# A change to a kernel

A Trainium2 kernel in raw Bass. Each change is traced through the code before it is run; then its result is given, and at the end why.

## The inputs

From the reference program:

~~~python
D_MODEL = 1024
BATCH = 1
SEQ = 256
DEPTH = 1
POOL_WIDTH = D_MODEL // 2
POOL_WINDOWS = (2, 4, 8, 16)
POOL_GROUPS = len(POOL_WINDOWS)
POOL_GROUP_DIM = POOL_WIDTH // POOL_GROUPS
HEAD_DIM = 64
ATTN_WIDTH = D_MODEL - POOL_WIDTH
ATTN_HEADS = ATTN_WIDTH // HEAD_DIM
MIX_WIDTH = POOL_WIDTH + ATTN_WIDTH
MOBA_BLOCK = 256
MOBA_TOPK = 3
Q_CHUNK = 128
ROPE_THETA = 10000.0
MEM_LEN = 256
XATTN_HEADS = 4
XATTN_HEAD_DIM = D_MODEL // XATTN_HEADS
D_FF = 2816
CONV_WIDTH = 3
EPS = 1e-6
GRID_W = 64
CTX_LEN = 256
N_HEADS = 6
QK_NOPE_DIM = 128
QK_ROPE_DIM = 64
V_HEAD_DIM = 128
Q_LORA_RANK = 384
KV_LORA_RANK = 256
MLA_WIDTH = N_HEADS * V_HEAD_DIM
FOURIER_GROUPS = 4
FOURIER_GROUP_DIM = 64
FOURIER_WIDTH = FOURIER_GROUPS * FOURIER_GROUP_DIM
MIX_WIDTH_2 = MLA_WIDTH + FOURIER_WIDTH
IN_PROJ_WIDTH = FOURIER_WIDTH + Q_LORA_RANK + KV_LORA_RANK + QK_ROPE_DIM
ROPE_BASE = 10000.0
Q_BLOCK = 128
N_EXPERTS = 32
TOP_K = 4
D_FF_2 = 1024
SWIGLU_LIMIT = 7.0
RMS_EPS = 1e-6
def setup_inputs(seed=0):
    out = dict(first_inputs(seed))
    for name, value in second_inputs(seed + 1).items():
        if name != "x":
            out[name + "_2"] = value
    return out
def setup_inputs(seed=0):
    import zlib
    import numpy as np
    out = dict(_drawn_inputs(seed))
    spreads = {}
    factors = {'q_norm_g': 2.785,
     'norm_xattn_g': 3.32,
     'xq_norm_g': 3.2,
     'conv_b': 4.195,
     'b_mod_2': 2.775,
     'norm_attn_pre_2': 3.139,
     'norm_attn_post_2': 3.244,
     'norm_ffn_post_2': 5.172,
     'norm_q_lat_2': 7.01,
     'norm_kv_lat_2': 5.187,
     'b_router_2': 3.148,
     'b_gate_2': 8.0,
     'b_up_2': 8.0,
     'b_down_2': 8.0}
    for name, (base, spread) in spreads.items():
        noise = np.random.default_rng([zlib.crc32(name.encode()), seed]).standard_normal(out[name].shape)
        drawn = base * np.exp(spread * noise) if base else spread * noise
        out[name] = __import__('jax').numpy.asarray(drawn.astype(out[name].dtype))
    for name, factor in factors.items():
        out[name] = (out[name] * factor).astype(out[name].dtype)
    return out
~~~

## The kernel

This version passes the check below. Parts that the changes do not touch are left out, as marked.

~~~python
import concourse.bass as bass
import numpy as np
from concourse import mybir
from contextlib import ExitStack
D, T, P = 1024, 256, 128
DC = D // P
RING = 12
TILES = 16
HEADS, HEAD = 8, 64
XHEADS, XHEAD = 4, 256
FF = 2816
FF_CHUNKS = FF // P
# ... lines 13 to 135 left out
GAIN_N = PARAM["mix_g"][1]
assert PARAM["mix_g"][0] == 0
def build_program(nc, input_in, mem_in, ctx_in, front_w, gate_w, up_w, down_w, table_in,
# ... lines 139 to 141 left out
    ACT, ALU, AX = mybir.ActivationFunctionType, mybir.AluOpType, mybir.AxisListType
    MUL, ADD, SUB = ALU.mult, ALU.add, ALU.subtract
    stack = ExitStack()
    with stack:
# ... lines 146 to 152 left out
        X = first[:, GAIN_N:GAIN_N + DC * T].rearrange("p (c t) -> p c t", c=DC)
        par = first[:, DC * T:]
        H = sb("normed", [P, DC, T])
# ... lines 156 to 169 left out
        stats = sb("stats", [P, 96])
# ... lines 171 to 215 left out
        XTOK = X[:, :, :].rearrange("p (t a) n -> p t (a n)", t=2)
# ... lines 217 to 274 left out
        bank = [stack.enter_context(nc.psum_tensor(f"bank{i}", [P, 512], F32)) for i in range(8)]
# ... lines 276 to 285 left out
        cross_bank = bank[4:8]
# ... lines 287 to 314 left out
        s_wide_h = sem("wide_normed_ready")
# ... lines 316 to 319 left out
        s_dve = sem("dve_step")
# ... lines 321 to 338 left out
        s_ff_sums = sem("ff_sums_done")
# ... lines 340 to 408 left out
        def normed_chunk(eng, stage, c):
            eng.wait_ge(s_wide_h, WIDE_NORMED.index(stage) * DC + c + 1)
# ... lines 411 to 691 left out
        def _(pe):
# ... lines 693 to 785 left out
            for w in "qk":
                for j in range(2):
                    project(f"{w}{j}", (FIRST_CHUNK[w] + j) * TILES, DC, h_of,
                            ready=(lambda k: normed_chunk(pe, "x", k)) if (w, j) == ("q", 0) else None)
# ... lines 790 to 885 left out
            for j in range(4):
                if j:
                    quartered(f"xq{j}")
                else:
                    project("xq0", FIRST_CHUNK["xq"] * TILES, DC, h_of, ready=lambda k: normed_chunk(pe, "xn", k))
# ... lines 891 to 899 left out
            def cross_scores(h):
                normed_stage(pe, "kx1")
                read(pe, f"xq{h}")
                for t in range(2):
                    for c in range(2):
                        mm = pe.matmul(cross_bank[h][:, t * T:(t + 1) * T],
# ... lines 906 to 1016 left out
            ff_up_matmuls(1, ff_up(1, slot, here, True), lambda k: normed_chunk(pe, "f", k))
# ... lines 1018 to 1129 left out
            def residual_rows(j):
                t, half = divmod(j, 2)
                o = begin(f"xt{j}")
                for c in range(4):
                    mm = pe.transpose(o[:, c * P:(c + 1) * P], X[:, 4 * half + c, t * P:(t + 1) * P], ident)
# ... lines 1135 to 1159 left out
            residual_rows(2)
            residual_rows(3)
            latent_attend(LHEADS - 1)
            read(pe, "fw")
            def mix_product(o, of, w, ks=range(4)):
                for k in ks:
                    mm = pe.matmul(o[:, :], of[:, k, :], w(k), start=(k == 0), stop=(k == 3))
                return mm
            def mix_tile(k_half, half):
                return lambda k: tile((FIRST_CHUNK["w2o"] + 2 * half + k_half) * TILES + 4 * k, 4)
            def mix_sum(w):
                return lambda k: w[:, k * 512:(k + 1) * 512]
            def mix_sums_here(n):
                pe.wait_ge(s_quarter, QUARTER_SUMS["mix_w"] + n)
            def turn_rows(t):
                for half in range(2):
                    pe.wait_ge(s_xnew, 2 * t + half + 1)
                    o = begin(f"yt{2 * t + half}")
                    for c in range(4):
                        at = (4 * half + c) * P
                        mm = pe.transpose(o[:, c * P:(c + 1) * P], XTOK[:, t, at:at + P], ident)
                    end(mm)
            def router_product(t):
                pe.wait_ge(s_rg, 1)
                for c in range(DC):
                    if c % 4 == 0:
                        read(pe, f"yt{2 * t + c // 4}")
                    q = c % 4
                    mm = pe.matmul(logits_of[t][32 * q:32 * (q + 1), :], router_g[:, c, :],
                                   YT[t][:, c * P:(c + 1) * P], start=(c < 4), stop=(c >= 4))
                mm.then_inc(s_lg, 1)
            def turn_logits(t):
                pe.wait_ge(s_lge, t + 1)
                pe.matmul(turned_of[t], logits_e[:, t * P:(t + 1) * P], const("fold"),
                          start=True, stop=True).then_inc(s_lt, 1)
            for k in range(4):
                read(pe, f"ao{k}")
            end(mix_product(begin("w2o0"), mix_of(0, 0), mix_tile(0, 0)))
            pe.wait_ge(s_in["wr"], 32)
            for c in range(DC):
                q = c % 4
                mm = pe.matmul(shift_at[32 * q:32 * (q + 1), :], router_w[:, c, :], mod[:, 3 * DC + c, :],
                               start=(c < 4), stop=(c >= 4))
            mm.then_inc(s_shift, 1)
            for k in range(4, LHEADS):
                read(pe, f"ao{k}")
            end(mix_product(begin("w2o1"), mix_of(1, 0), mix_tile(1, 0)))
            mix_sums_here(1)
            end(mix_product(begin("w2o2"), mix_s[0], mix_sum(mix_t1)))
            mix_sums_here(2)
            end(mix_product(begin("w2o3"), mix_s[1], mix_tile(0, 0)))
            pe.wait_ge(s_shift_w, 1)
            pe.matmul(shift_row_at, shift_wide, const("fold"), start=True, stop=True).then_inc(s_shift, 1)
            end(mix_product(begin("w2o4"), mix_s[3], mix_tile(1, 1)))
            mix_sums_here(3)
            end(mix_product(begin("w2o5"), mix_s[2], mix_tile(0, 1)))
            turn_rows(0)
            mix_sums_here(4)
            o = begin("w2o6")
            last = mix_of(1, 1), mix_sum(mix_t4)
            mix_product(o, *last, range(0, 2))
            router_product(0)
            mix_product(o, *last, range(2, 3))
            turn_logits(0)
            end(mix_product(o, *last, range(3, 4)))
            def gather_half(t, half):
                to = (bank_down, bank_turn)[half]
                for c in range(4):
                    at = (4 * half + c) * P
                    mm = pe.matmul(to[:, c * P:(c + 1) * P], XTOK[:, t, at:at + P], PICK[:, t, :],
                                   start=(t == 0 and c == 0), stop=(t == 1), skip_group_check=True)
                return mm
            keep_warm(8, slot_bank("gt"))
            turn_rows(1)
            pe.wait_ge(s_choice, 1)
            pe.matmul(rank_of_half[0], const("before"), picked[:, 0, :], start=True,
                      stop=True).then_inc(s_rk, 1)
            keep_warm(2, slot_bank("gt"))
            router_product(1)
            keep_warm(1, slot_bank("gt"))
# ... lines 1240 to 1252 stand in the diff
                for t in range(2):
                    for q in range(4):
                        mm = pe.matmul(o[32 * q:32 * (q + 1), t * P:(t + 1) * P], gates[:, t, :], ident,
                                       start=True, stop=True)
                end(mm)
            def sum_base():
                for name in ("w2o6", "yt2", "yt3", "gt"):
                    read(pe, name)
                pe.wait_ge(s_in["moe_tables"], 16)
                for part in range(2):
                    if part:
                        pe.wait_ge(s_base, 4)
                    for t in range(2):
                        for half in range(2):
                            q = 2 * half + part
                            of = slice(32 * q, 32 * (q + 1))
                            mm = pe.matmul(total[2 * t + half][:, part * T:(part + 1) * T],
                                           gates_t[of, t * P:(t + 1) * P], b_down[of, :],
                                           start=(part == 0), stop=True, skip_group_check=True)
                            if part == 0:
                                mm.then_inc(s_base, 1)
            def gather(g, bank_read):
                pe.wait_ge(s_picked, g + 1)
                for half, to in enumerate((bank_down, bank_gate)):
                    if half == 1:
                        bank_read()
                    for c in range(4):
                        for t in range(2):
                            at = (4 * half + c) * P
                            mm = pe.matmul(to[:, c * P:(c + 1) * P], XTOK[:, t, at:at + P],
                                           PICK[:, t, :], start=(t == 0), stop=(t == 1))
                    mm.then_inc(s_gath, 1)
            def in_ring(r, moved=None):
                slot = (r + FIRST_SLOT) % RING
                here = 16 * (r // RING + 1)
                if moved is None and r in (RING, RING + 2):
                    pe.wait_ge(refill_here[(r - RING) // 2], 16)
                elif moved is None and r in SINGLY:
                    pe.wait_ge(expert_here[slot + 1], 16)
                else:
                    pe.wait_ge(expert_here[slot - slot % 2], here if moved is None else moved + here)
                return ring[:, slot, :]
            def expert_product(to, tokens, chunks, first, turns):
                for c in chunks:
                    at = first + c
                    if turns is None and at in SINGLES:
                        pe.wait_ge(single_here[SINGLES.index(at)], 16)
                        weights = single_slab[SINGLES.index(at)]
                    elif turns is None and at in STASHED:
                        pe.wait_ge(stash_here[at - STASHED.start], 16)
                        weights = stash[at - STASHED.start]
                    elif turns is None and at in LATE:
                        pe.wait_ge(late_here[at - LATE.start], 16)
                        weights = late_slab[at - LATE.start]
                    elif turns is None:
                        weights = in_ring(ring_turn(at))
                    else:
                        weights = in_ring(at, turns * 16)
                    for i in range(2):
                        k = 2 * c + i
                        for half in range(2):
                            mm = pe.matmul(to[half * SLOTS:(half + 1) * SLOTS, :], tokens(k),
                                           weights[:, half * D + i * HALF:half * D + (i + 1) * HALF],
                                           start=(k == 0), stop=(k == DC - 1))
                    mm.then_inc(s_chunk, 1)
            def member(m):
                return lambda k: XS[:, k, m * SLOTS:(m + 1) * SLOTS]
            def activated(b):
                def operand(k):
                    at = (2 * (k % 4) + k // 4) * SLOTS
                    return expert_act[b][:, at:at + SLOTS]
                return operand
            def turn_blocks(of, done):
                for j in range(4):
                    mm = pe.transpose(bank_turn[:, j * P:(j + 1) * P], of[:, j * P:(j + 1) * P], ident)
                mm.then_inc(done, 1)
            def turn_weights():
                for t in range(2):
                    mm = pe.transpose(bank_gate[:, t * P:(t + 1) * P], PICKG[:, t, :], ident)
                mm.then_inc(s_gt, 1)
# ... lines 1333 to 1405 left out
            for half in range(2):
                gather_half(1, half).then_inc(s_gath, 1)
# ... lines 1408 to 1544 left out
        def _(act):
            n_act, n_sq = [0], [0]
            def step(ins):
                ins.then_inc(s_act, 1)
                n_act[0] += 1
                act.wait_ge(s_act, n_act[0])
# ... lines 1551 to 1554 left out
            def wide_squares(pair_ready, of=lambda j: X[:, 2 * j:2 * j + 2, :], to=SQ):
# ... lines 1556 to 1558 left out
            def gained_squares(ready, to, gain, done):
                for j in range(4):
                    ready(j)
                    for c in (2 * j, 2 * j + 1):
                        act.activation(to[:, c, :], X[:, c, :], ACT.Copy, scale=param(gain, c)).then_inc(done, 1)
                    act.activation(SQ[:, 2 * j:2 * j + 2, :], X[:, 2 * j:2 * j + 2, :], ACT.Square)\
# ... lines 1565 to 1578 left out
            def load_table(function):
                act.activation(stats[:, 80:81], eps[:, 0:1], function)
# ... lines 1581 to 1625 left out
            def exps(ranges, unit, at, in_, scale):
                act.wait_ge(s_max, unit + 1)
                for i, (a, b) in enumerate(ranges):
                    ins = act.activation(PR[:, at, a:b], in_[:, a:b], ACT.Exp,
                                         bias=stats[:, 2 * (unit % 8) + i:2 * (unit % 8) + i + 1],
                                         scale=scale,
                                         accum_out=stats[:, 32 + 2 * (unit % 8) + i:
# ... lines 1633 to 1667 left out
            def cross_exps(h):
                unit = HEADS + h
                act.wait_ge(s_max, unit + 1)
                for t in range(2):
                    at = 2 * (unit % 8) + t
                    ins = act.activation(PR[:, h, t * T:(t + 1) * T], cross_bank[h][:, t * T:(t + 1) * T],
                                         ACT.Exp, bias=stats[:, at:at + 1],
                                         scale=q_scale[:, 2 * h + t:2 * h + t + 1],
                                         accum_out=stats[:, 32 + at:33 + at])
# ... lines 1677 to 1823 left out
            def row_squares(of, at, half):
                return act.activation(junk[half], of, ACT.Square,
                                      accum_out=stats[:, at + half:at + half + 1])
# ... lines 1827 to 1829 left out
            def mean_base(at, base):
                step(act.activation(stats[:, base:base + 1], stats[:, at:at + 1], ACT.Identity,
                                    bias=eps[:, 0:1], scale=1.0 / D))
            def mean_root(at, base, to, done):
                act.activation(stats[:, to:to + 1], stats[:, at:at + 1], ACT.Sqrt,
                               bias=stats[:, base:base + 1], scale=1.0 / D).then_inc(done, 1)
# ... lines 1836 to 1868 left out
            for t in range(2):
                act.activation(top_x[:, t, 0:4], top_v[:, t, 0:4], ACT.Exp, bias=stats[:, 64 + t:65 + t],
                               scale=1.0, accum_out=stats[:, 66 + t:67 + t]).then_inc(s_gate_v, 1)
# ... lines 1872 to 1931 left out
            def out_squares(t, half):
                act.activation(up_n, total[2 * t + half][:, :], ACT.Square,
                               accum_out=stats[:, 70 + 2 * t + half:71 + 2 * t + half]).then_inc(s_out_sq, 1)
# ... lines 1935 to 1944 left out
        def _(dve):
            n_dve, n_h, n_soft, n_rot = [0], [0], [0], [0]
            def step(ins, to=s_dve, n=n_dve):
                ins.then_inc(to, 1)
                n[0] += 1
                dve.wait_ge(to, n[0])
# ... lines 1951 to 1957 left out
            def norm_residual(gain, rstd):
                for c in range(DC):
                    dve.scalar_tensor_tensor(out=H[:, c, :], in0=X[:, c, :], scalar=param(gain, c),
# ... lines 1961 to 2012 left out
            for j in range(4):
                dve.wait_ge(s_in[f"x{j // 2}"], 16)
                for c in (2 * j, 2 * j + 1):
                    dve.tensor_scalar(KX[:, c, :], X[:, c, :], param("mix_g", c), None, MUL)\
# ... lines 2017 to 2094 left out
            def normalise(ranges, unit, at):
                s = stats[:, 32 + 2 * (unit % 8):34 + 2 * (unit % 8)]
# ... lines 2097 to 2103 left out
            def causal_max(h):
# ... lines 2105 to 2109 left out
                dve.tensor_reduce(stats[:, 2 * h:2 * h + 1], p[:, 0:P], AX.X, ALU.max, negate=True)
                step(dve.tensor_reduce(stats[:, 2 * h + 1:2 * h + 2], p[:, P:3 * P], AX.X, ALU.max,
                                       negate=True), s_max, n_max)
# ... lines 2113 to 2134 left out
                dve.tensor_tensor(t2, b11, t1, SUB).then_inc(s_quarter, 1)
                dve.wait_ge(s_quarter, QUARTER_SUMS[name] + 3)
                dve.tensor_tensor(t4, b10, t2, SUB).then_inc(s_quarter, 1)
            def quarter_inputs(stage, ready):
                s1, s2, s3, s4 = quarter_a[stage]
                a = lambda k_half, t: quarter_of(stage, k_half, t)
                ready()
                dve.tensor_tensor(s1, a(0, 1), a(1, 1), ADD).then_inc(s_quarter, 1)
                dve.tensor_tensor(s3, a(0, 0), a(0, 1), SUB).then_inc(s_quarter, 1)
                dve.wait_ge(s_quarter, QUARTER_SUMS[stage] + 1)
                dve.tensor_tensor(s2, s1, a(0, 0), SUB).then_inc(s_quarter, 1)
                dve.wait_ge(s_quarter, QUARTER_SUMS[stage] + 3)
                dve.tensor_tensor(s4, a(1, 0), s2, SUB).then_inc(s_quarter, 1)
            def two(ap):
                return ap.rearrange("p (c n) -> p c n", c=2)
            def quarters_added(name):
                j, work = int(name[2]), quarter_work[name[:2]]
                x = wide(X, 2 * j)
                one, six, both = work[:, 0:P], work[:, P:2 * P], work[:, 2 * P:4 * P]
                o = slot_bank(name + "a")
                full(dve, name + "a")
                step(dve.tensor_copy(one, o[:, 0:P]), s_merge, n_merge)
                dve.tensor_tensor(x[:, 0:P], o[:, 0:P], x[:, 0:P], ADD)
                step(dve.tensor_tensor(six, o[:, P:2 * P], one, ADD), s_merge, n_merge)
                dve.tensor_tensor(two(both), two(o[:, 2 * P:4 * P]), over(six, 2), ADD)
                evac(dve, dve.tensor_tensor(x[:, 3 * P:4 * P], o[:, 3 * P:4 * P], x[:, 3 * P:4 * P], ADD), name + "a")
                dve.tensor_tensor(x[:, P:3 * P], both, x[:, P:3 * P], ADD)
                step(dve.tensor_tensor(x[:, 3 * P:4 * P], both[:, 0:P], x[:, 3 * P:4 * P], ADD), s_merge, n_merge)
                full(dve, name)
                evac(dve, dve.tensor_tensor(x[:, 0:3 * P], slot_bank(name)[:, 0:3 * P], x[:, 0:3 * P], ADD), name)
            def quarters_out(name, of):
                six, o = quarter_work[quarter_stage(name)][:, 0:P], slot_bank(name + "a")
                full(dve, name + "a")
                step(dve.tensor_copy(of[:, 0:P], o[:, 0:P]), s_merge, n_merge)
                step(dve.tensor_tensor(six, o[:, P:2 * P], of[:, 0:P], ADD), s_merge, n_merge)
                step(dve.tensor_tensor(two(of[:, P:3 * P]), two(o[:, 2 * P:4 * P]), over(six, 2), ADD), s_merge, n_merge)
                evac(dve, dve.tensor_tensor(of[:, 3 * P:4 * P], o[:, 3 * P:4 * P], of[:, P:2 * P], ADD), name + "a")
                full(dve, name)
                evac(dve, dve.tensor_tensor(of[:, 0:3 * P], slot_bank(name)[:, 0:3 * P], of[:, 0:3 * P], ADD), name)
            def added(name):
                j = int(name[2])
                full(dve, name)
                evac(dve, dve.tensor_tensor(X[:, 2 * j:2 * j + 2, :], pair(slot_bank(name)),
                                            X[:, 2 * j:2 * j + 2, :], ADD), name)
            quarter_weights("wo1")
            quarter_inputs("wo", lambda: [read(dve, f"o{j}") for j in range(4)])
            quarter_weights("wo2")
            added("wo0")
            quarter_weights("wo3")
            quarters_added("wo1")
            quarters_added("wo2")
            add_squares("xn", 1)
            add_squares("xn", 2)
            quarters_added("wo3")
            quarter_weights("xq1")
            add_squares("xn", 3)
            quarter_inputs("xq", lambda: normed_chunk(dve, "xn", DC - 1))
            full(dve, "xn_sum")
            evac(dve, dve.tensor_scalar(x_mean[:, :], slot_bank("xn_sum")[:, 0:2], EPS / D, EPS * EPS,
                                        MUL, ADD), "xn_sum")
            quarter_weights("xq2")
            quarters_out("xq1", wide(QK, 2))
            quarter_weights("xq3")
            def query_mean(j):
                name = f"xqs{j}"
                full(dve, name)
                evac(dve, dve.scalar_tensor_tensor(
                    out=pair(q_scale[:, 4 * j:4 * j + 4]), in0=pair(slot_bank(name)[:, 0:4]),
                    scalar=1.0 / XHEAD, in1=over(x_mean[:, :], 2), op0=MUL, op1=ADD), name)
            def query_scale(j):
                dve.wait_ge(s_q_root, j + 1)
                step(dve.reciprocal(q_scale[:, 4 * j:4 * j + 4], q_scale[:, 4 * j:4 * j + 4]))
            squared(dve, "xq1")
            add_heads(0)
            quarters_out("xq2", wide(QK, 4))
            query_mean(0)
            query_scale(0)
            quarters_out("xq3", wide(QK, 6))
            squared(dve, "xq3")
            add_heads(1)
# ... lines 2215 to 2224 stand in the diff
                normalise(((0, T), (T, 2 * T)), HEADS + h, h)
            cross_max(0)
            query_mean(1)
            query_scale(1)
            cross_max(1)
            cross_normalise(0)
            cross_max(2)
            cross_normalise(1)
            cross_max(3)
            cross_normalise(2)
            cross_normalise(3)
            quarter_weights("xo1")
            quarter_weights("xo2")
            def ff_weight_sums(f):
                i = SEVEN.index(f)
                w, slot, here = ff_ring(f)
                t1, t2, t4 = ff_b[i % 2]
                dve.wait_ge(chunk_here[slot], here)
                if i >= 2:
                    dve.wait_ge(s_ff_up, SEVEN[i - 2] + 1)
                b00, b10, b01, b11 = [weight_part(w, k_half, half) for half in range(2) for k_half in range(2)]
                dve.tensor_tensor(t1, b01, b00, SUB).then_inc(s_ff_sums, 1)
                dve.wait_ge(s_ff_sums, WEIGHT_SUMS[f] + 1)
                dve.tensor_tensor(b01, b11, b01, SUB).then_inc(s_ff_sums, 1)
                dve.tensor_tensor(t2, b11, t1, SUB).then_inc(s_ff_sums, 1)
                dve.wait_ge(s_ff_sums, WEIGHT_SUMS[f] + 3)
                dve.tensor_tensor(t4, b10, t2, SUB).then_inc(s_ff_sums, 1)
            quarter_inputs("xo", lambda: [read(dve, f"co{h}") for h in range(4)])
            take_mod(0)
            squared(dve, "ctx")
            halve(KX, "ctx")
            added("xo0")
            quarter_weights("xo3")
            quarters_added("xo1")
            ff_weight_sums(2)
            add_squares("f", 1)
            quarters_added("xo2")
            add_squares("f", 2)
            quarters_added("xo3")
            add_squares("f", 3)
            def norm_context(j):
                if j == 0:
                    read(dve, "ctx_sum")
                    dve.wait_ge(s_in["ctx"], 16)
                    step(dve.reciprocal(ctx_rstd[:, :], ctx_rstd[:, :]))
                    for c in range(DC):
                        ins = dve.scalar_tensor_tensor(out=CT[:, c, :], in0=CT[:, c, :],
                                                       scalar=gains[:, 1, c:c + 1], in1=ctx_rstd[:, :],
                                                       op0=MUL, op1=MUL)
                    step(ins)
                elif j == 1:
                    for c in range(DC):
                        ins = dve.tensor_scalar(CT[:, c, :], CT[:, c, :], mod[:, c, 1:2], None, ADD)
                    normed(ins)
            dve.wait_ge(s_f_root, 1)
            step(dve.reciprocal(SQ[:, 0, :], SQ[:, 0, :]))
            norm_residual("ffn_g", SQ[:, 0, :])
            dve.wait_ge(s_ff_up, 1)
            dve.tensor_tensor(first_up, pair(ff_bank[0][:, :]), over(SQ[:, 0, :], 2), MUL).then_inc(s_ff_first, 1)
            def ff_taps(f, b):
                dve.wait_ge(s_ff_base, f + 1)
                for half in range(2):
                    ps, to = ff_source(f, half), ff_conv[half][b]
                    for back, taps in ((1, "conv_w1"), (2, "conv_w0")):
                        w = par[:, bass.ds(PARAM[taps][0] + half * FF_CHUNKS + f, 1)]
                        ins = dve.scalar_tensor_tensor(out=to[:, back:T], in0=ps[:, 0:T - back],
                                                       scalar=w, in1=to[:, back:T], op0=MUL, op1=ADD)
                        if half == 1 and back == 2:
                            ins.then_inc(s_ff_conv, 1)
                        else:
                            ins.then_inc(s_ff_tap, 1)
                            dve.wait_ge(s_ff_tap, f * 3 + 2 * half + back)
            def ff_gate(f, b):
                dve.wait_ge(s_ff_silu, f + 1)
                dve.wait_ge(s_ff_conv, f + 1)
# ... lines 2300 to 2305 stand in the diff
                dve.tensor_tensor(s2, s1, token_half(0, 0), SUB).then_inc(s_ff_sums, 1)
                dve.wait_ge(s_ff_sums, INPUT_SUMS + 3)
                dve.tensor_tensor(s4, token_half(1, 0), s2, SUB).then_inc(s_ff_sums, 1)
            def ff_merge(f):
                i = SEVEN.index(f)
                one, six, seventh, fifth = [ff_read[i % 2][:, j * P:(j + 1) * P] for j in range(4)]
                dve.wait_ge(s_ff_read, 3 * i + 2)
                dve.tensor_tensor(six, six, one, ADD).then_inc(s_ff_sums, 1)
                dve.wait_ge(s_ff_sums, MERGES[f] + 1)
                dve.tensor_tensor(seventh, seventh, six, ADD).then_inc(s_ff_sums, 1)
                dve.wait_ge(s_ff_sums, MERGES[f] + 2)
                dve.tensor_tensor(ff_u[i % 2][:, 3 * P:4 * P], fifth, seventh, ADD).then_inc(s_ff_sums, 1)
                dve.wait_ge(s_ff_up, f + 1)
                dve.tensor_tensor(ff_u[i % 2][:, P:3 * P].rearrange("p (c n) -> p c n", c=2),
                                  ff_bank[2 * ((f + 1) % 2) + 1][:, P:3 * P].rearrange("p (c n) -> p c n", c=2),
# ... lines 2321 to 2328 stand in the diff
            for f in range(1, FF_CHUNKS):
                if f == FF_CHUNKS - 1:
                    ff_merge(f)
                    ff_taps(f - 1, (f - 1) % 4)
                    ff_taps(f, f % 4)
                else:
                    if f - 1 in SEVEN:
                        ff_taps(f - 1, (f - 1) % 4)
                    if f in SEVEN:
                        ff_merge(f)
                    else:
                        ff_taps(f, f % 4)
                if f > 4:
                    dve.wait_ge(s_ff_down, (f - 1) // 2 - 1)
                ff_gate(f - 1, (f - 1) % 4)
                if f > 1 and f + 2 in SEVEN:
                    ff_weight_sums(f + 2)
                if f == 5:
                    norm_context(0)
                elif f == 9:
                    norm_context(1)
                for n in MODULATED_AT.get(f, ()):
                    modulate(n // DC, n % DC)
            dve.wait_ge(s_ff_down, (FF_CHUNKS - 1) // 2 - 1)
            ff_gate(FF_CHUNKS - 1, (FF_CHUNKS - 1) % 4)
            for n in MODULATED_AT[FF_CHUNKS]:
                modulate(n // DC, n % DC)
            dve.wait_ge(s_ff_down, FF_CHUNKS // 2)
            for j in range(4):
                dve.tensor_tensor(X[:, 2 * j:2 * j + 2, :], pair(ff_total[j]),
                                  X[:, 2 * j:2 * j + 2, :], ADD).then_inc(s_res, 1)
            def times_rstd(name, rs):
                read(dve, name)
                step(dve.reciprocal(rs, rs))
                for j in range(4):
                    dve.tensor_tensor(H[:, 2 * j:2 * j + 2, :], X[:, 2 * j:2 * j + 2, :], over(rs, 2),
                                      MUL).then_inc(s_rs, 1)
            for j in range(1, 4):
                add_squares("n", j)
            dve.wait_ge(s_res, 4)
            times_rstd("n_sum", MIX[:, 0, :])
            take_mod(1)
            fold(2, "apost", 2, 0, False, s_gains)
            take_mod(2)
            fold(3, "fpre", 4, 0, True)
            fold(4, "fpost", 5, 0, False, s_gains)
            quarter_weights("xrq")
            quarter_inputs("in2", lambda: modulated_chunk(dve, "n", DC - 1))
            quarter_weights("xql")
            squared(dve, "kv")
            dve.tensor_tensor(SQ[:, 0:2, :], SQ[:, 0:2, :], SQ[:, 2:4, :], ADD).then_inc(s_sum, 1)
            quarters_out("xrq", first_latents)
            quarter_weights("xfo")
            read(dve, "kvs")
            rs = SQ[:, 0:2, :]
            step(dve.reciprocal(rs, rs))
            for c in range(2):
                for t in range(2):
                    kv = KVL[:, c, t * T:(t + 1) * T]
                    ins = dve.scalar_tensor_tensor(out=kv, in0=kv, scalar=param("kvlat_g", c),
                                                   in1=SQ[:, t, :], op0=MUL, op1=MUL)
            normed(ins)
            quarters_out("xql", wide(QL, 1))
            quarters_out("xfo", wide(UF, 0))
            dve.wait_ge(s_in["dft"], 48)
            rotate(KX[:, 2:3, :], KX[:, 7:8, :], cos2, sin2, 1)
            read(dve, "qls")
            step(dve.reciprocal(SQ[:, 4, :], SQ[:, 4, :]))
            scale_all(QL, QL, lambda c: param("qlat_g", c), SQ[:, 4, :], 3)
            rotate(QR[:, 0:2, :], SQ[:, 5:7, :], cos2, sin2, 2)
            rotate(QR[:, 2:3, :], SQ[:, 7:8, :], cos2, sin2, 1)
            def latent_max(h, t):
                for i in range(2):
                    unit = latent_unit(h, t, i)
                    at = 2 * ((HEADS + XHEADS + unit) % 8)
                    dve.wait_ge(s_scored, unit + 1)
                    step(dve.tensor_reduce(stats[:, at:at + 1], score_bank[t][i][:, :], AX.X, ALU.max,
                                           negate=True))
                    step(dve.tensor_scalar(stats[:, at:at + 1], stats[:, at:at + 1],
                                           (NOPE + ROPE) ** -0.5, None, MUL), s_max, n_max)
# ... lines 2409 to 2468 left out
            def rstd(at, root_done, t):
                dve.wait_ge(root_done, t + 1)
                return dve.reciprocal(stats[:, at:at + 1], stats[:, at:at + 1])
            def new_rows(t):
                step(rstd(74 + t, s_mix_root, t))
                for half in range(2):
                    at = slice(half * HALF, (half + 1) * HALF)
                    dve.scalar_tensor_tensor(out=XTOK[:, t, at], in0=XTOK[:, t, at],
                                             scalar=stats[:, 74 + t:75 + t], in1=RTOK[:, t, at],
# ... lines 2478 to 2487 left out
            def top_logits(t):
                dve.wait_ge(s_lt, t + 1)
                step(dve.scalar_tensor_tensor(out=logits[:, t, :], in0=turned_of[t],
                                              scalar=stats[:, 82 + t:83 + t], in1=shift_row,
# ... lines 2492 to 2498 left out
            def sum_choice(t):
                step(dve.tensor_reduce(picked[:, t, :], choice[:, t, :, :].rearrange("p k e -> p e k"),
                                       AX.X, ADD), s_choice, n_choice)
# ... lines 2502 to 2506 left out
            def pick_half(t, ranks):
                for m, rank_of in enumerate(ranks):
                    ins = dve.tensor_scalar(PICK[:, t, m * SLOTS:(m + 1) * SLOTS], iota[:, 0:SLOTS],
                                            rank_of(t), stats[:, 82 + t:83 + t], ALU.is_equal, MUL)
# ... lines 2511 to 2569 left out
            for t in range(2):
                ins = dve.tensor_scalar(stats[:, 64 + t:65 + t], top_v[:, t, 0:1], -1.0, None, MUL)
# ... lines 2572 to 2611 left out
            def pick_wide(e):
                for t in range(2):
                    ins = dve.tensor_scalar(PICK[:, t, :], const("slots"), rank[:, t, bass.ds(e, 1)],
                                            stats[:, 82 + t:83 + t], ALU.is_equal, MUL)
# ... lines 2616 to 2644 left out
            for t in range(2):
                dve.wait_ge(s_gate_v, t + 1)
                step(dve.reciprocal(stats[:, 68 + t:69 + t], stats[:, 66 + t:67 + t]))
                step(dve.tensor_tensor(choice[:, t, :, :], choice[:, t, :, :],
                                       bcast(top_x[:, t, 0:TOPK], E), MUL))
                step(dve.tensor_reduce(gates[:, t, :], choice[:, t, :, :].rearrange("p k e -> p e k"),
                                       AX.X, ADD))
                ins = dve.tensor_scalar(gates[:, t, :], gates[:, t, :], stats[:, 68 + t:69 + t], None, MUL)
# ... lines 2653 to 2681 left out
            step(dve.tensor_reduce(extra_f, table_e, AX.X, ADD))
            step(dve.tensor_copy(extra_e[:, :], extra_f))
            step(dve.tensor_tensor(table_e, table_e, over(blocks_e, 16), MUL))
            step(dve.tensor_reduce(extra_base, table_e, AX.X, ADD))
# ... lines 2686 to 2735 left out
            def mean_base(t):
                dve.wait_ge(s_out_sq, t + 1)
                dve.tensor_scalar(stats[:, 84 + t:85 + t], stats[:, 70 + 2 * t:71 + 2 * t], 1.0 / D, EPS,
                                  MUL, ADD).then_inc(s_out_base, 1)
            def final(t):
                step(rstd(74 + t, s_root, t))
                for half in range(2):
                    at = slice(half * HALF, (half + 1) * HALF)
                    dve.scalar_tensor_tensor(out=UTOK[:, t, at], in0=UTOK[:, t, at],
                                             scalar=stats[:, 74 + t:75 + t], in1=XTOK[:, t, at],
# ... lines 2746 to 2758 left out
        at, n = TABLE[name]
# ... lines 2760 to 2842 left out
        at, n = PARAM[name]
# ... lines 2844 to 2861 left out
        at = 64 * (g % 2)
# ... lines 2863 to 2893 left out
~~~

## The check

Each version is built for the chip and then run in the instruction-level simulator with its race detector on. The run must end, and the outputs must be finite and agree with the reference within bounds. A version can fail by a data race, a semaphore race, a deadlock, NaN or inf, wrong values, a read of memory that it has not written, or a refusal by the build. The simulator fills memory that was never written with NaN and refuses most reads of bytes that still belong to an earlier tile.

## Change 1, to the kernel above

~~~diff
--- before.py
+++ after.py
@@ -1240,13 +1240,13 @@
             turn_logits(1)
             pe.wait_ge(s_pick0, 1)
             gather_half(0, 0)
+            gather_half(0, 1)
             pe.wait_ge(s_choice, 2)
             pe.matmul(rank_of_half[1], ones[:, :], picked[:, 0, :], start=True, stop=False)
             pe.matmul(rank_of_half[1], const("before"), picked[:, 1, :], start=False,
                       stop=True).then_inc(s_rk, 1)
             pe.matmul(counts_at, ones[:, :], picked[:, 0, :], start=True, stop=False)
             pe.matmul(counts_at, ones[:, :], picked[:, 1, :], start=False, stop=True).then_inc(s_rk, 1)
-            gather_half(0, 1)
             def turn_gates():
                 pe.wait_ge(s_router, 2)
                 o = begin("gt")
@@ -2215,10 +2215,9 @@
             def cross_max(h):
                 at = 2 * ((HEADS + h) % 8)
                 dve.wait_ge(s_cross_scored, h + 1)
-                for i in range(2):
-                    step(dve.tensor_reduce(stats[:, at + i:at + i + 1], cross_bank[h][:, i * T:(i + 1) * T],
-                                           AX.X, ALU.max, negate=True))
                 s = stats[:, at:at + 2]
+                step(dve.tensor_reduce(s, cross_bank[h][:, :].rearrange("p (t n) -> p t n", t=2),
+                                       AX.X, ALU.max, negate=True))
                 step(dve.tensor_tensor(s, s, q_scale[:, 2 * h:2 * h + 2], MUL), s_max, n_max)
             def cross_normalise(h):
                 dve.wait_ge(s_exp, HEADS + h + 1)
@@ -2300,6 +2299,7 @@
                 dve.tensor_tensor(ff_act[b], ff_conv[0][b], ff_conv[1][b], MUL).then_inc(s_ff_act, 1)
             def ff_input_sums():
                 s1, s2, s3, s4 = ff_a
+                normed_chunk(dve, "f", DC - 1)
                 dve.tensor_tensor(s1, token_half(0, 1), token_half(1, 1), ADD).then_inc(s_ff_sums, 1)
                 dve.tensor_tensor(s3, token_half(0, 0), token_half(0, 1), SUB).then_inc(s_ff_sums, 1)
                 dve.wait_ge(s_ff_sums, INPUT_SUMS + 1)
@@ -2321,8 +2321,8 @@
                                   over(six, 2), ADD).then_inc(s_ff_sums, 1)
                 dve.wait_ge(s_ff_sums, MERGES[f] + 4)
                 dve.wait_ge(s_ff_read, 3 * i + 3)
+            ff_input_sums()
             ff_taps(0, 0)
-            ff_input_sums()
             ff_weight_sums(3)
             fold(0, "apre", 1, 0, True)
             fold(1, "apre", 1, 1, True)
~~~

### Trace

1. The diff, in order.
 - PE: `gather_half(0, 1)` moves above `pe.wait_ge(s_choice, 2)` and four small matmuls. It touches `bank_turn`, `XTOK[:, 0, 512:1024]`, `PICK[:, 0, :]`.
 - DVE `cross_max`: two `[P,256]` reductions become one `[P,2,256]` to `[P,2]`. It touches `stats`, `cross_bank[h]`, `s_dve`.
 - DVE `ff_input_sums`: a new wait on `s_wide_h`, stage "f", chunk 7.
 - DVE: `ff_input_sums()` moves above `ff_taps(0, 0)`. It touches `ff_a`, `H`, `s_ff_sums`.

2. Operands of the moved gather. For c = 0..3, `at = (4 + c) * P` gives 512, 640, 768, 896. Is all of it written? `turn_rows(0)` waited `s_xnew` at 1 and 2, so both halves of row block 0 are there. `PICK[:, 0, :]` is read whole by `gather_half(0, 0)` after `s_pick0 >= 1`, and half 1 reads the same columns. Operands close.

3. Accumulation bits. c = 0 has `start=True`, clearing `bank_turn`'s bits; c = 1..3 find them clear and overwrite. Later `gather_half(1, 1)` uses `start=False, stop=True` and adds. The four small matmuls now fall between, with `start=True` into `rank_of_half[1]` and `counts_at`. If either lay in `bank_turn`, its start would clear the gather's bits, and t = 1 would overwrite. In the old order the gather's own start would follow those matmuls. The bank assignments are left out. The later `gather` calls `bank_read()` before writing `bank_gate`, while the first gather goes to `bank_turn`; this suggests that the small results live in `bank_gate`, but does not prove it.

4. Bank conflict. The old place came after `s_choice >= 2`, hence after DVE's `top_logits(1)` had read `turned_of[1]`. Now the PE may write `bank_turn` while that read runs. The Trainium skill's PSUM page states that two engines on one bank and quadrant collide even at different bytes. This bites only if `turned_of[1]` or a PSUM `shift_row` lies in `bank_turn`; those lines are left out. No printed line puts them there.

5. `cross_max`. For h = 0, `at = 0`; h = 3, `at = 6`. Input: 512 fp32, exactly one bank, viewed `[P,2,256]`; axis X leaves `[P,2]`, matching `s = stats[:, at:at+2]`. Maxima per token block are the same as before: columns 0..255 and 256..511. One PSUM input, SBUF output, legal for VectorE. Are both halves scored? `s_cross_scored >= h + 1` already preceded both reductions.

6. Its semaphore. `step` adds 1 and waits the running `n_dve`, so one increment fewer shifts self-counted waits together. The following multiply still waits for the reduction before touching `s`, and still signals `s_max`. No printed foreign wait uses `s_dve`. `cross_exps` reads `stats` after `s_max >= 9 + h`, unchanged.

7. New wait: `WIDE_NORMED.index("f") * 8 + 8`. Can it be reached? PE uses the same value through `lambda k: normed_chunk(pe, "f", k)` with k = 7. DVE issues `norm_residual("ffn_g", ...)`, writing H for c = 0..7, before this point; its increment line is left out, but PE's use shows the count must arrive, and nothing printed makes it depend on later DVE work. Once it passes, all H chunks read by `token_half` are complete, closing the same-engine read-after-write.

8. Increment order on `s_ff_sums`. Weight sums for 2, then input sums (+1..+4), then weight sums for 3. `ff_taps` increments only `s_ff_tap` and `s_ff_conv`, so `INPUT_SUMS` and `WEIGHT_SUMS[3]` keep their order. Within the function s2 waits +1 for s1, and s4 waits +3 for s2.

9. Lifetime of `ff_a`. The move loses the cover of `s_ff_base >= 1` and of the taps. Could `ff_a` overlay `SQ[:, 0, :]` or `first_up`, still in use by DVE or ACT? Its placement is left out. PE's reads for chunk 0 are ended by `dve.wait_ge(s_ff_up, 1)`. ACT's use of `first_up` is no longer awaited, so an overlay there would race. No printed line shows one.

10. `ff_taps(0, 0)` now waits later on the queue. PE's chunk 1 and ACT's base for chunk 0 need nothing from the taps, and the sums need only H, so no cycle forms.

11. Weighing. Shapes, counts and the new wait hold. The riskiest accesses are `bank_turn` before `s_choice` 2 and `ff_a` before `s_ff_base` 1. The printed `s_pick0` and `s_wide_h` waits cover their inputs, while hidden placement decides their outputs. A pass is forecast, with a data race as the main alternative.

Verdict before the run: it passes the check (chance of passing: 73 in 100).

### Result

The version passed the check.

## Why change 1 passed

A near version failed with a data race:

~~~text
RaceCondition: Single-core race (core 0)
READ(normed) without proper synchronization with prior op WRITE(normed) which is DVE instruction #312, but this READ is only synchronized with DVE instructions through #311.
[cut]
~~~

From that version to this one:

~~~diff
--- before.py
+++ after.py
@@ -2300,4 +2300,5 @@
             def ff_input_sums():
                 s1, s2, s3, s4 = ff_a
+                normed_chunk(dve, "f", DC - 1)
                 dve.tensor_tensor(s1, token_half(0, 1), token_half(1, 1), ADD).then_inc(s_ff_sums, 1)
                 dve.tensor_tensor(s3, token_half(0, 0), token_half(0, 1), SUB).then_inc(s_ff_sums, 1)
~~~

The easiest break was the read of `H` in `ff_input_sums`, now called before `ff_taps(0, 0)`. `norm_residual("ffn_g", SQ[:, 0, :])` writes `H` on DVE, and the sums read it there through `token_half`.

In the old order, `ff_taps(0, 0)` stood between them. Its waits on `s_ff_tap` need the completion of DVE instructions issued after the norm writes, which likely ordered those writes too. Moving the call removes that cover. The wait `dve.wait_ge(s_ff_up, 1)` is no substitute: `first_up` is `ff_bank[0]` times `over(SQ[:, 0, :], 2)`, so chunk 0 was likely formed from values not yet normed, without reading `H`.

The added `normed_chunk(dve, "f", DC - 1)` waits for all eight chunks. The near version differs only by lacking it. Its message reports a read of `normed`, the buffer of `H`, synchronized through DVE #311 while the write is #312. The last printed self-wait before the norm writes is the `step` on the reciprocal of `SQ[:, 0, :]`, so #311 is likely that reciprocal, #312 the first norm write, and the reader the first sum that touches its chunk.

The deciding rule is in the message and agrees with the Trainium skill's VectorE page: the DRAIN does not make a same-engine read-after-write safe.

The merged reduction keeps both 256-column maxima, and `step` still orders it before the multiply.

The trace in hindsight. Step 7 decided the case: it named the same-engine read-after-write on `H` and the wait that closes it. Step 9 noted that the move loses the cover of the taps but asked this only about `ff_a`, not about `H`, where the near version fails.

Steps 3, 4 and 9 rested on left-out placements of `counts_at`, `rank_of_half`, `turned_of` and `ff_a`; step 3 added a guess from `bank_read()`. Step 10 rested on left-out PE and ACT lines. For the simulator, the pass settles these doubts: no reported conflict in `bank_turn` or overlay race on `ff_a`, no deadlock, and values within bounds. On a chip they are not run.

To carry over. When a DVE block is moved ahead of another whose self-waits stood between it and an earlier DVE write, check that a completion wait covering the last chunk written still precedes the first read. A wait on another engine counts only if that engine's work depended on those writes or on the completion of a DVE compute instruction issued after them.
